# Earlier weight-panel loads and LoRA products in the mixer, and earlier high/low splitting of the projection operands in cross attention

A Trainium2 kernel in raw Bass, reviewed for correctness before it was run.

## The reference

~~~python
import jax, jax.numpy as jnp
from jax import lax
import numpy as np
D_MODEL = 1024
BATCH = 1
SEQ = 1024
DEPTH = 1
CHUNK = 64
N_MEM = 256
RMS_EPS = 1e-6
ATT_HEADS = 16
ATT_KV_HEADS = 2
ATT_HEAD_DIM = 64
ATT_GROUP = ATT_HEADS // ATT_KV_HEADS
ATT_DIM = ATT_HEADS * ATT_HEAD_DIM
KV_DIM = ATT_KV_HEADS * ATT_HEAD_DIM
ATT_WINDOW = 128
WIN_CHUNKS = ATT_WINDOW // CHUNK
BAND = WIN_CHUNKS * CHUNK
NEG_INF = -1e30
RWKV_HEAD = 64
RWKV_HEADS = D_MODEL // RWKV_HEAD
RWKV_DIM = RWKV_HEADS * RWKV_HEAD
LORA_W = 64
LORA_A = 64
LORA_G = 128
RWKV_SHIFT_SIZES = (RWKV_DIM, RWKV_DIM, RWKV_DIM, LORA_W, LORA_A, LORA_G)
RWKV_SHIFT_DIM = 3 * RWKV_DIM + LORA_W + LORA_A + LORA_G
GN_EPS = 64e-5
IN_SIZES = (ATT_DIM, KV_DIM, KV_DIM, RWKV_SHIFT_DIM, D_MODEL, D_MODEL)
D_IN = ATT_DIM + 2 * KV_DIM + RWKV_SHIFT_DIM + 2 * D_MODEL
X_HEADS = 4
X_HEAD_DIM = D_MODEL // X_HEADS
D_FF = 2816
kernel_name = 'hybrid_swa_sinks_rwkv7_macaron_block'
def _split(z, sizes):
    return jnp.split(z, [int(s) for s in np.cumsum(sizes)[:-1]], axis=-1)
def rmsnorm(x, g):
    xf = x.astype(jnp.float32)
    y = xf * lax.rsqrt(jnp.mean(xf * xf, axis=-1, keepdims=True) + RMS_EPS)
    return (y * g.astype(jnp.float32)).astype(x.dtype)
def swiglu(h, w_gate, w_up, w_down):
    return (jax.nn.silu(h @ w_gate) * (h @ w_up)) @ w_down
def token_shift_mix(z, mu):
    prev = jnp.pad(z, ((0, 0), (1, 0), (0, 0)))[:, :-1]
    return z + (prev - z) * mu
def alibi_slopes(n):
    return 2.0 ** (-8.0 * jnp.arange(1, n + 1, dtype=jnp.float32) / n)
def window_gqa_sinks(q, k, v, sinks):
    b, s, _ = q.shape
    nc = s // CHUNK
    pad = BAND - CHUNK
    qc = q.reshape(b, nc, CHUNK, ATT_KV_HEADS, ATT_GROUP, ATT_HEAD_DIM)
    kp = jnp.pad(k, ((0, 0), (pad, 0), (0, 0))).reshape(b, nc + WIN_CHUNKS - 1, CHUNK, ATT_KV_HEADS, ATT_HEAD_DIM)
    vp = jnp.pad(v, ((0, 0), (pad, 0), (0, 0))).reshape(b, nc + WIN_CHUNKS - 1, CHUNK, ATT_KV_HEADS, ATT_HEAD_DIM)
    kb = jnp.concatenate([kp[:, j:j + nc] for j in range(WIN_CHUNKS)], axis=2)
    vb = jnp.concatenate([vp[:, j:j + nc] for j in range(WIN_CHUNKS)], axis=2)
    scores = jnp.einsum('bcqhgd,bckhd->bchgqk', qc, kb).astype(jnp.float32) * (ATT_HEAD_DIM ** -0.5)
    qi = jnp.arange(CHUNK)[:, None]
    kj = jnp.arange(BAND)[None, :]
    dist = jnp.abs(qi + pad - kj).astype(jnp.float32)
    slopes = alibi_slopes(ATT_HEADS).reshape(ATT_KV_HEADS, ATT_GROUP)
    scores = scores - slopes[:, :, None, None] * dist
    key_pos = jnp.arange(nc)[:, None] * CHUNK + jnp.arange(BAND)[None, :] - pad
    scores = jnp.where((key_pos >= 0)[None, :, None, None, None, :], scores, NEG_INF)
    sink = jnp.broadcast_to(sinks.astype(jnp.float32).reshape(ATT_KV_HEADS, ATT_GROUP, 1, 1),
                            scores.shape[:-1] + (1,))
    probs = jax.nn.softmax(jnp.concatenate([scores, sink], axis=-1), axis=-1)[..., :BAND]
    out = jnp.einsum('bchgqk,bckhd->bcqhgd', probs.astype(v.dtype), vb)
    return out.reshape(b, s, ATT_DIM)
def rwkv7_time_mix(zr, zk, zv, uw, ua, ug, w0, w2, a0, a2, g2, k_k, k_a, r_k, ln_w, ln_b):
    b, s, _ = zr.shape
    f32 = jnp.float32
    def heads(t):
        return t.reshape(b, s, RWKV_HEADS, RWKV_HEAD)
    w_log = -jax.nn.softplus(-(w0 + jnp.tanh(uw) @ w2)) - 0.5
    decay = jnp.exp(-jnp.exp(w_log.astype(f32)))
    a = jax.nn.sigmoid(a0 + ua @ a2)
    g = jax.nn.sigmoid(ug) @ g2
    kk = heads(zk * k_k).astype(f32)
    kk = kk / jnp.maximum(jnp.sqrt(jnp.sum(kk * kk, axis=-1, keepdims=True)), 1e-12)
    k = zk * (1 + (a - 1) * k_a)
    r_h, k_h, v_h = heads(zr), heads(k), heads(zv)
    a_h = heads(a).astype(f32)
    seq_in = tuple(jnp.moveaxis(t.astype(f32), 1, 0)
                   for t in (r_h, heads(decay), k_h, v_h, -kk, kk * a_h))
    def step(state, inp):
        r_t, w_t, k_t, v_t, a_t, b_t = inp
        sa = jnp.einsum('bhvk,bhk->bhv', state, a_t)
        state = state * w_t[:, :, None, :] + sa[..., None] * b_t[:, :, None, :] + v_t[..., None] * k_t[:, :, None, :]
        return state, jnp.einsum('bhvk,bhk->bhv', state, r_t)
    s0 = jnp.zeros((b, RWKV_HEADS, RWKV_HEAD, RWKV_HEAD), f32)
    _, y = lax.scan(step, s0, seq_in)
    y = jnp.moveaxis(y, 0, 1)
    mu = jnp.mean(y, axis=-1, keepdims=True)
    var = jnp.mean(jnp.square(y - mu), axis=-1, keepdims=True)
    y = ((y - mu) * lax.rsqrt(var + GN_EPS)).reshape(b, s, RWKV_DIM)
    y = y * ln_w.astype(f32) + ln_b.astype(f32)
    bonus = jnp.sum((r_h * k_h * r_k).astype(f32), axis=-1, keepdims=True) * v_h.astype(f32)
    y = y + bonus.reshape(b, s, RWKV_DIM)
    return (y * g.astype(f32)).astype(zr.dtype)
def memory_cross_attention(h, m, w_cq, w_ckv, w_co):
    b, s, _ = h.shape
    q = (h @ w_cq).reshape(b, s, X_HEADS, X_HEAD_DIM)
    mk, mv = _split(m @ w_ckv, (D_MODEL, D_MODEL))
    mk = mk.reshape(b, -1, X_HEADS, X_HEAD_DIM)
    mv = mv.reshape(b, -1, X_HEADS, X_HEAD_DIM)
    scores = jnp.einsum('bshd,bmhd->bhsm', q, mk).astype(jnp.float32) * (X_HEAD_DIM ** -0.5)
    probs = jax.nn.softmax(scores, axis=-1)
    out = jnp.einsum('bhsm,bmhd->bshd', probs.astype(mv.dtype), mv).reshape(b, s, D_MODEL)
    return out @ w_co
def setup_inputs(seed: int = 0) -> dict:
    key = jax.random.key(seed)
    ks = jax.random.split(key, 32)
    f32 = jnp.float32
    def nrm(k, shape, scale):
        return jax.random.normal(k, shape, f32) * scale
    def gain(k, shape):
        return 1.0 + nrm(k, shape, 0.02)
    L, D = DEPTH, D_MODEL
    return {
        'x': nrm(ks[0], (BATCH, SEQ, D), 1.0),
        'mem': nrm(ks[1], (BATCH, N_MEM, D), 1.0),
        'ffn1_norm': gain(ks[2], (L, D)),
        'ffn1_w_gate': nrm(ks[3], (L, D, D_FF), D ** -0.5),
        'ffn1_w_up': nrm(ks[4], (L, D, D_FF), D ** -0.5),
        'ffn1_w_down': nrm(ks[5], (L, D_FF, D), D_FF ** -0.5),
        'mix_norm': gain(ks[6], (L, D)),
        'w_in': nrm(ks[7], (L, D, D_IN), D ** -0.5),
        'attn_sinks': nrm(ks[8], (L, ATT_HEADS), 0.5),
        'rwkv_mu': jax.random.uniform(ks[9], (L, RWKV_SHIFT_DIM), f32),
        'rwkv_w0': jax.random.uniform(ks[10], (L, RWKV_DIM), f32, -6.0, 0.0),
        'rwkv_w2': nrm(ks[11], (L, LORA_W, RWKV_DIM), 0.1 * LORA_W ** -0.5),
        'rwkv_a0': nrm(ks[12], (L, RWKV_DIM), 0.1),
        'rwkv_a2': nrm(ks[13], (L, LORA_A, RWKV_DIM), LORA_A ** -0.5),
        'rwkv_g2': nrm(ks[14], (L, LORA_G, RWKV_DIM), LORA_G ** -0.5),
        'rwkv_k_k': 0.85 + nrm(ks[15], (L, RWKV_DIM), 0.05),
        'rwkv_k_a': 1.0 + nrm(ks[16], (L, RWKV_DIM), 0.05),
        'rwkv_r_k': nrm(ks[17], (L, RWKV_HEADS, RWKV_HEAD), 0.1),
        'rwkv_ln_w': gain(ks[18], (L, RWKV_DIM)),
        'rwkv_ln_b': nrm(ks[19], (L, RWKV_DIM), 0.02),
        'w_out': nrm(ks[20], (L, D, D), D ** -0.5),
        'cross_norm': gain(ks[21], (L, D)),
        'mem_norm': gain(ks[22], (L, D)),
        'w_cq': nrm(ks[23], (L, D, D), D ** -0.5),
        'w_ckv': nrm(ks[24], (L, D, 2 * D), D ** -0.5),
        'w_co': nrm(ks[25], (L, D, D), D ** -0.5),
        'ffn2_norm': gain(ks[26], (L, D)),
        'ffn2_w_gate': nrm(ks[27], (L, D, D_FF), D ** -0.5),
        'ffn2_w_up': nrm(ks[28], (L, D, D_FF), D ** -0.5),
        'ffn2_w_down': nrm(ks[29], (L, D_FF, D), D_FF ** -0.5),
        'final_norm': gain(ks[30], (D,)),
    }
def reference(x, mem, ffn1_norm, ffn1_w_gate, ffn1_w_up, ffn1_w_down, mix_norm, w_in, attn_sinks,
              rwkv_mu, rwkv_w0, rwkv_w2, rwkv_a0, rwkv_a2, rwkv_g2, rwkv_k_k, rwkv_k_a, rwkv_r_k,
              rwkv_ln_w, rwkv_ln_b, w_out, cross_norm, mem_norm, w_cq, w_ckv, w_co,
              ffn2_norm, ffn2_w_gate, ffn2_w_up, ffn2_w_down, final_norm):
    for l in range(DEPTH):
        x = x + 0.5 * swiglu(rmsnorm(x, ffn1_norm[l]), ffn1_w_gate[l], ffn1_w_up[l], ffn1_w_down[l])
        h = rmsnorm(x, mix_norm[l])
        q, k, v, z_rwkv, gate_a, gate_b = _split(h @ w_in[l], IN_SIZES)
        zr, zk, zv, uw, ua, ug = _split(token_shift_mix(z_rwkv, rwkv_mu[l]), RWKV_SHIFT_SIZES)
        o_a = window_gqa_sinks(q, k, v, attn_sinks[l])
        o_b = rwkv7_time_mix(zr, zk, zv, uw, ua, ug, rwkv_w0[l], rwkv_w2[l], rwkv_a0[l], rwkv_a2[l],
                             rwkv_g2[l], rwkv_k_k[l], rwkv_k_a[l], rwkv_r_k[l], rwkv_ln_w[l], rwkv_ln_b[l])
        merged = jax.nn.sigmoid(gate_a) * o_a + jax.nn.sigmoid(gate_b) * o_b
        x = x + merged @ w_out[l]
        x = x + memory_cross_attention(rmsnorm(x, cross_norm[l]), rmsnorm(mem, mem_norm[l]),
                                       w_cq[l], w_ckv[l], w_co[l])
        x = x + 0.5 * swiglu(rmsnorm(x, ffn2_norm[l]), ffn2_w_gate[l], ffn2_w_up[l], ffn2_w_down[l])
    return rmsnorm(x, final_norm)
_drawn_inputs = setup_inputs
def setup_inputs(seed=0):
    import zlib
    import numpy as np
    out = dict(_drawn_inputs(seed))
    spreads = {}
    factors = {'ffn1_norm': 5.924,
     'mix_norm': 4.68,
     'attn_sinks': 64.0,
     'rwkv_w2': 27.523,
     'rwkv_a0': 5.778,
     'rwkv_k_k': 22.445,
     'rwkv_k_a': 4.031,
     'rwkv_ln_w': 64.0,
     'rwkv_ln_b': 64.0,
     'cross_norm': 8.0,
     'mem_norm': 8.0,
     'ffn2_norm': 30.035,
     'final_norm': 7.686}
    for name, (base, spread) in spreads.items():
        noise = np.random.default_rng([zlib.crc32(name.encode()), seed]).standard_normal(out[name].shape)
        drawn = base * np.exp(spread * noise) if base else spread * noise
        out[name] = __import__('jax').numpy.asarray(drawn.astype(out[name].dtype))
    for name, factor in factors.items():
        out[name] = (out[name] * factor).astype(out[name].dtype)
    return out
~~~

## The kernel before

This version passed the check below.

Parts that the change does not touch are left out, as marked.

~~~python
import concourse.bass as bass
from concourse import mybir
from contextlib import ExitStack
import numpy as np
F32 = mybir.dt.float32
F32R = mybir.dt.float32r
ACT = mybir.ActivationFunctionType
ALU = mybir.AluOpType
AX = mybir.AxisListType
ds = bass.ds
P = 128
SBUF_WORDS = 53000
BASE_WORDS = 10114
D = 1024
KT = D // P
T = 1024
HALF = 512
NF = 2816 // P
CH = 64
NC = HALF // CH
PAIRS = 8
NMEM = 256
MT = NMEM // P
XH = 4
RMS_EPS = 1e-6
GN_EPS = 64e-5
LEVELS = [2, 4, 8, 16, 32]
C_DECAY = -0.5 * float(np.exp(-0.5))
PAR = ["ffn1_norm", "mix_norm", "cross_norm", "mem_norm", "ffn2_norm", "final_norm", "mu_r", "mu_k", "mu_v",
       "w0", "a0", "k_k", "k_a", "r_k", "ln_w", "ln_b", "sink"]
NPAR = len(PAR)
COLS = {"q": 0, "ak": 1024, "av": 1152, "r": 1280, "k": 2304, "v": 3328, "u": 4352, "ug": 4480, "ga": 4608,
# ... lines 33 to 52 left out
def build(nc, d, out, x_spill, m_spill):
    table, where = constants()
    ctx = ExitStack()
    with ctx:
        def sem(name):
            return ctx.enter_context(nc.semaphore(name))
        BASE = BASE_WORDS
        arena = ctx.enter_context(nc.sbuf_tensor("arena", [P, BASE], F32))
        opened = []
        work = [None]
        bank = ctx.enter_context(nc.psum_tensor("bank", [P, 8, 512], F32))
# ... lines 64 to 90 left out
        def open_work(scope):
            work[0] = scope.enter_context(nc.sbuf_tensor(f"work{len(opened)}", [P, SBUF_WORDS - BASE], F32))
# ... lines 93 to 221 left out
        def ffn(done, w_gate, w_up, w_down, norm_name):
            GROUPS = NF // 2
# ... lines 224 to 226 left out
            work[0] = scope.enter_context(nc.sbuf_tensor(f"ffn_work{done}", [P, n_f32], F32))
            raw = [open_ffn(KT, P) for _ in range(3)]
            sg = open_ffn(2, T)
            def two_parts(name, *dims):
                return [scope.enter_context(nc.sbuf_tensor(f"{name}_{part}{done}", [P, *dims], F32R))
# ... lines 232 to 247 left out
            with nc.Block() as block:
# ... lines 249 to 259 left out
                def _(pool):
# ... lines 261 to 266 left out
                    def subtract_low(g, i):
                        pool.wait_ge(s_high, g * 6 + (sp0 + i + 1))
                        nc.gpsimd.tensor_tensor(w[1][:, i], raw[i % 3], w[0][:, i].bitcast(F32),
                                                ALU.subtract).then_inc(s_low, 1)
                    for i in range(3):
                        subtract_low(0, i)
# ... lines 273 to 313 left out
                def _(act):
                    A = nc.scalar.activation
                    def round_high(g, i):
                        act.wait_ge(s_raw[i % 3], g * 32 + (raw0 + i // 3 * 16 + 16))
                        if i < 4:
                            act.wait_ge(s_gu, g * 4 + (u0 + 2 + i // 2 * 2))
                        else:
                            act.wait_ge(s_down, g * 16 + (d0 + 16))
                        A(w[0][:, i], raw[i % 3], ACT.Copy).then_inc(s_high, 1)
                    def activate(g, f):
                        for n in range(2):
# ... lines 325 to 330 left out
                            act.wait_ge(s_down, g * 16 + (d0 + 16))
                            A(a[0][:, f, n * HALF:(n + 1) * HALF], part, ACT.Copy).then_inc(s_ah, 1)
                    def group(g, last):
                        for f in range(2):
# ... lines 335 to 348 left out
                def _(dve):
                    V = nc.vector
                    nrm.dve(dve)
                    with dve.Fori(0, GROUPS) as g:
                        for u in range(4):
# ... lines 354 to 359 left out
                            V.tensor_tensor(a[1][:, f, tok], sg[:, f, tok], a[0][:, f, tok].bitcast(F32),
                                            ALU.subtract).then_inc(s_al, 1)
                        for v in range(16):
                            n, o = v // 8, v % 8
# ... lines 364 to 381 left out
        def shared():
# ... lines 383 to 395 left out
            with nc.Block() as block:
# ... lines 397 to 409 left out
                def _(pool):
                    nc.gpsimd.memset(kd[:, :, 0:CH], 0.0).then_inc(s_pad, 1)
                    nc.gpsimd.memset(vT[:, 0:CH], 0.0).then_inc(s_pad, 1)
                    nc.gpsimd.memset(raw[:, :, 0:1], 0.0).then_inc(s_pad, 1)
                    nrm.pool(pool)
                @block.tensor
                def _(pe):
                    nrm.pe(pe)
                    for j in range(5):
                        pe.wait_ge(s_pan[j], 32 if j < 2 else 16)
                        if j >= 3:
                            pe.wait_ge(s_stored, j - 2)
                        for kt in range(KT):
                            if j == 0:
                                nrm.wait(pe, kt)
                            for n in range(2):
                                last = nc.tensor.matmul(bank[:, 2 * (j % 3) + n, :], panel[j][:, kt],
                                                        hT[:, kt, n * HALF:(n + 1) * HALF],
                                                        start=kt == 0, stop=kt == KT - 1)
                        last.then_inc(s_ready, 1)
                    pe.wait_ge(s_pad, 3)
                    pe.wait_ge(s_stored, 5)
# ... lines 432 to 438 left out
                def _(act):
                    nrm.act(act)
                    dst = [kd[:, 0, CH:], kd[:, 1, CH:], vT[:, CH:], raw[:, 0, 1:], raw[:, 1, 1:]]
                    for j in range(5):
                        act.wait_ge(s_ready, j + 1)
                        b = 2 * (j % 3)
                        nc.scalar.activation(dst[j], bank[:, b:b + 2, :].rearrange("p a b -> p (a b)"),
                                             ACT.Copy).then_inc(s_stored, 1)
                    act.wait_ge(s_mix, 2)
                    nc.scalar.activation(uT[0:CH, :], uT[0:CH, :], ACT.Tanh).then_inc(s_u, 1)
                    act.wait_ge(s_mix, 4)
                    nc.scalar.activation(ugT[:], ugT[:], ACT.Tanh, scale=0.5).then_inc(s_u, 1)
                @block.vector
                def _(dve):
# ... lines 453 to 467 left out
                    dve.wait_ge(s_u, 2)
                    nc.vector.tensor_scalar(ugT[:], ugT[:], 0.5, 0.5, ALU.mult, ALU.add).then_inc(s_u, 1)
                    dve.wait_ge(s_u, 3)
        shared()
        def mixer():
# ... lines 473 to 507 left out
            def S(name):
                if name not in sems:
                    sems[name] = own.enter_context(nc.semaphore(name))
# ... lines 511 to 526 left out
            PROJ = ["k", "r", "v", "q", "ga", "gb"]
            UNITS = 2 * len(PROJ)
# ... lines 529 to 532 left out
            DVE_STEPS = 60
            GROUPS = [slice(0, NC // 2), slice(NC // 2, NC)]
            FILL = [{"scores": 1, "sums": 4, "scale": 2, "probs": 2, "values": 3, "back": 1, "tokens": 1,
# ... lines 536 to 538 left out
            PRE_UNITS = 2
            FIRST_UNIT = [8, UNITS + PRE_UNITS]
# ... lines 541 to 552 left out
            with nc.Block() as block:
                @block.sync
                def _(sp):
# ... lines 556 to 559 left out
                    def load_lora(col):
                        sp.dma_start(lora[0:CH, 0, :], d["w2"][:, ds(col, P)]).then_inc(s_lora, 16)
                        sp.dma_start(lora[CH:P, 1, :], d["a2"][:, ds(col, P)]).then_inc(s_lora, 16)
                        sp.dma_start(lora[:, 2, :], d["g2"][:, ds(col, P)]).then_inc(s_lora, 16)
                    def write_merged(p, h):
                        sp.wait_ge(S("merged_ready"), p * 2 + (h + 1))
                        sp.dma_start(m_spill[:, h * HALF:][:, ds(p * T, HALF)], mrg[h][:]).then_inc(s_mw[h], 16)
                    def load_after(j, col, used):
                        sp.wait_ge(S("proj_ready"), used)
                        load(j, col)
                    sp.wait_ge(s_zero, 1)
                    for j in range(3):
                        load(j, 0)
                    load_lora(0)
                    load_after(3, 0, 2)
                    with sp.Fori(0, PAIRS - 1) as p:
                        load_after(4, p * P, p * UNITS + 4)
                        load_after(5, p * P, p * UNITS + 6)
                        load_after(0, (p + 1) * P, p * UNITS + 8)
                        load_after(1, (p + 1) * P, p * UNITS + 10)
                        load_after(2, (p + 1) * P, p * UNITS + 12)
                        write_merged(p, 0)
                        load_after(3, p * P + P, p * UNITS + 14)
                        sp.wait_ge(S("lora_ready"), p * 2 + 2)
                        load_lora(p * P + P)
                        write_merged(p, 1)
                    load_after(4, (PAIRS - 1) * P, (PAIRS - 1) * UNITS + 4)
                    load_after(5, (PAIRS - 1) * P, (PAIRS - 1) * UNITS + 6)
                    for h in range(2):
                        write_merged(PAIRS - 1, h)
                    for h in range(2):
                        sp.wait_ge(s_mw[h], 16 * PAIRS + 16)
                @block.gpsimd
                def _(pool):
                    G = nc.gpsimd
                    G.memset(lora[:], 0.0).then_inc(s_zero, 1)
                    G.memset(zraw[:, :, 0:1], 0.0).then_inc(s_zero, 1)
                    G.memset(minus_half[:], -0.5).then_inc(s_zero, 1)
                    for t in (q_bd, b_bd, sa_bd, s_bd[0], s_bd[1]):
                        G.memset(t[:], 0.0).then_inc(s_zero, 1)
                    pool.wait_ge(s_zero, 15)
                    with pool.Fori(0, PAIRS) as p:
                        for h in range(2):
                            def wait(name, k=1, j=1):
                                pool.wait_ge(S(name), p * (2 * k) + (h * k + j))
                            for j in range(3):
                                if h == 0:
                                    pool.wait_ge(S("proj_stored"), p * UNITS + (2 + 2 * j + 2))
                                if h == 1 and j == 0:
                                    pool.wait_ge(S("y_stored"), p * 2 + 1)
                                if h == 0 and j == 0:
                                    pool.wait_ge(S("pair_done"), p + 1)
                                G.tensor_tensor(diff[j], zraw[:, j, h * HALF:(h + 1) * HALF],
                                                zraw[:, j, 1 + h * HALF:1 + (h + 1) * HALF],
                                                ALU.subtract).then_inc(S("diff_ready"), 1)
                            wait("kk_sums_stored")
                            G.tensor_tensor(root[:], root_in[:], minus_half[:], ALU.pow).then_inc(S("kk_rooted"), 1)
                            wait("cum_ready")
                            G.tensor_tensor(t1[:], cum[:], ld[:], ALU.subtract).then_inc(S("cum_before_ready"), 1)
                            for n, m in enumerate(LEVELS):
                                if n == 0:
# ... lines 621 to 630 left out
                def _(pe):
# ... lines 632 to 636 left out
                    def big(p, unit, kt):
                        j, n = unit % UNITS // 2, unit % 2
                        if kt == 0:
                            if n == 0:
                                pe.wait_ge(s_slot[j % 3], p * 32 + (unit // UNITS * 32 + j // 3 * 16 + 16))
                            pe.wait_ge(S("proj_stored"), p * UNITS + (unit + 1))
                        last = mm(bank[:, n, :], panel[j % 3][:, kt], hT[:, kt, n * HALF:(n + 1) * HALF],
                                  start=kt == 0, stop=kt == KT - 1)
                        if kt == KT - 1:
                            last.then_inc(S("proj_ready"), 1)
                    def body(p, last_pair):
                        g = p // 4
                        for h in range(2):
                            tok = slice(h * HALF, (h + 1) * HALF)
                            filling = Filling(h, last_pair)
                            def wait(name, k=1, j=1):
                                pe.wait_ge(S(name), p * (2 * k) + (h * k + j))
                            def fill(point):
                                for unit, kt in filling.take(point):
                                    big(p, unit, kt)
                            if h == 0:
                                pe.wait_ge(S("proj_stored"), p * UNITS + 10)
                            for n in range(NC):
                                w0 = (h * NC + n) * CH
                                last = mm(two(2)[:, n, :], q_bd[:, h * NC + n, :],
                                          flat(kd)[:, ds(g * (CH + T) + w0, P)], start=True, stop=True)
                            last.then_inc(S("att_scores_ready"), 1)
                            fill("scores")
                            wait("kk_squared")
                            for n in range(4):
                                last = mm(bank[:, 4, 2 * n:2 * n + 2], t1[:, n * P:(n + 1) * P],
                                          c("bd_ones")[:, ::CH], start=True, stop=True)
                            last.then_inc(S("kk_summed"), 1)
                            if h == 0:
                                pe.wait_ge(s_lora, p * 48 + 48)
                            for n, src in enumerate((uT, uT, ugT)):
                                last = mm(bank[:, 5 + n, :], lora[:, n, :], src[:, tok], start=True, stop=True)
                            last.then_inc(S("lora_ready"), 1)
                            fill("sums")
                            wait("kk_spread")
                            for n in range(4):
                                last = nc.tensor.transpose(bank[:, 4, n * P:(n + 1) * P],
                                                           spread[:, n].rearrange("p a b -> p (a b)"), c("ident"))
                            last.then_inc(S("kk_scale_ready"), 1)
                            fill("scale")
                            wait("att_exp_done")
                            for n in range(NC):
                                last = nc.tensor.transpose(two(2)[:, n, :], prob[:, n, :], c("ident"))
                            last.then_inc(S("probs_transposed"), 1)
                            fill("probs")
                            wait("prob_t_stored")
                            for n in range(NC):
                                last = mm(one(5)[:, n, :], prob_t[:, n, :],
# ... lines 690 to 745 left out
                            wait("rk_ready")
                            mm(bank[:, 7, :], c("bd_ones"), t2[:], start=True, stop=True).then_inc(S("bonus_ready"), 1)
                            def outputs(n):
                                pe.wait_ge(S("s_bd_ready"), p * 17 + (h * NC + n + 1))
# ... lines 750 to 752 left out
                                mm(one(6)[:, n, :], s_bd[n % 2][:], ar[:, n, 1, :], start=False,
                                   stop=True).then_inc(S("y_ready"), 1)
                            wait("xt_bd_ready", 2, 2)
                            for n in range(NC):
                                pe.wait_ge(S("state_ready"), p * 17 + (h * NC + n + 1))
                                mm(bank[:, 2, 0:CH], a_bd[:, n, :], s_st[:], start=True, stop=False)
                                mm(bank[:, 2, 0:CH], lak_bd[:, n, :], v_st[:, n, :], start=False,
                                   stop=True).then_inc(S("p1_ready"), 1)
                                if n > 0:
                                    outputs(n - 1)
                                wait("p1_stored", NC, n + 1)
                                mm(bank[:, 3, 0:CH], xt_bd[:, n, :], p1[:], start=True,
                                   stop=True).then_inc(S("sa_ready"), 1)
                                fill("chunk")
                                wait("sa_stored", NC, n + 1)
                                mm(bank[:, 4, 0:CH], b_tok[:, n, :], sa_st[:], start=True, stop=False)
                                mm(bank[:, 4, 0:CH], k_tok[:, n, :], v_st[:, n, :], start=False,
                                   stop=True).then_inc(S("state_sum_ready"), 1)
                                fill("state")
                            outputs(NC - 1)
                            wait("y_stored")
                            mm(bank[:, 2, :], c("bd_ones"), ld[:], start=True, stop=True).then_inc(S("mean_ready"), 1)
                            fill("mean")
                            wait("yc_squared")
# ... lines 777 to 796 left out
                def _(act):
                    A = nc.scalar.activation
                    def store(p, unit):
                        j, n = unit % UNITS // 2, unit % 2
                        src = bank[:, n, :]
                        tok = slice(n * HALF, (n + 1) * HALF)
                        act.wait_ge(S("proj_ready"), p * UNITS + (unit + 1))
                        if j < 3:
                            if unit == UNITS:
# ... lines 806 to 817 left out
                    def body(p, last_pair):
                        for h in range(2):
# ... lines 820 to 826 left out
                            stores("scores")
                            wait("km_ready")
                            A(t1[:], km[:], ACT.Square, scale=pv("k_k")).then_inc(S("kk_squared"), 1)
                            A(kk[:], km[:], ACT.Copy, scale=pv("k_k")).then_inc(S("kk_unscaled"), 1)
                            if h == 1 and not last_pair:
                                for unit in range(UNITS, FIRST_UNIT[1]):
                                    store(p, unit)
                            wait("lora_ready")
                            A(ld[:], bank[:, 5, :], ACT.Tanh, bias=half[:, 0:1],
                              scale=0.5).then_inc(S("decay_tanh"), 1)
                            A(av[:], bank[:, 6, :], ACT.Tanh, bias=half[:, 1:2], scale=0.5)
                            A(g_out[:], bank[:, 7, :], ACT.Copy, scale=0.5).then_inc(S("lora_stored"), 1)
                            wait("decay_tanh")
                            A(ld[:], ld[:], ACT.Copy, bias=C_DECAY, scale=C_DECAY).then_inc(S("ld_ready"), 1)
                            wait("vm_ready")
                            for e in range(2):
# ... lines 843 to 854 left out
                            wait("probs_transposed")
                            A(flat(prob_t), flat(bank[:, 2:4, :]), ACT.Copy).then_inc(S("prob_t_stored"), 1)
                            stores("probs")
                            stores("values")
# ... lines 859 to 863 left out
                            wait("b_tok_ready")
                            A(flat(b_tok), flat(bank[:, 2:4, :]), ACT.Copy).then_inc(S("b_tok_stored"), 1)
                            wait("a_st_ready")
                            for e in range(2):
# ... lines 868 to 870 left out
                            for e in range(2):
                                A(hs(v_st, e), bd(two(6), e), ACT.Copy)
                            A(flat(v_tok), flat(bank[:, 6:8, :]), ACT.Copy).then_inc(S("v_tok_stored"), 1)
                            stores("tokens")
                            stores("triangles")
                            for n in range(5):
                                if n > 0:
                                    for q in range(2):
                                        wait("xt_transposed", 8, 2 * (n - 1) + q + 1)
                                        A(flat(x_bd[:, GROUPS[q]]), bank[:, 6 + q, :],
                                          ACT.Copy).then_inc(S("x_bd_stored"), 1)
                                stores("level")
                                if n < 4:
                                    for q in range(2):
                                        wait("xt_stored", 8, 2 * n + q + 1)
                                        A(bd(xt_bd, 1, GROUPS[q]), hs(xt_st, 1)[:, GROUPS[q]],
                                          ACT.Copy).then_inc(S("xt_bd_lower_stored"), 1)
                            for n in range(NC):
                                wait("sa_stored", NC, n + 1)
# ... lines 890 to 901 left out
                            wait("y_ready", NC, NC)
                            A(ld[:], bank[:, 6, :], ACT.Copy).then_inc(S("y_stored"), 1)
                            stores("mean")
                            wait("yc_ready")
# ... lines 906 to 918 left out
                def _(dve):
                    V = nc.vector
# ... lines 921 to 928 left out
                    with dve.Fori(0, PAIRS) as p:
# ... lines 930 to 942 left out
                        for h in range(2):
# ... lines 944 to 970 left out
                            V.tensor_tensor(prob[:], prob[:], mx.unsqueeze(2).broadcast_to([P, NC, P]),
                                            ALU.subtract).then_inc(S("att_shifted"), 1)
                            wait("kk_summed")
                            V.tensor_scalar(root_in[:], bank[:, 4, 0:8].rearrange("p (a b) -> p a b", a=4), 1e-24,
# ... lines 975 to 1076 left out
                            if h == 0:
                                dve.wait_ge(S("proj_stored"), p * UNITS + 14)
                            wait("oa_stored")
                            link(V.scalar_tensor_tensor(out=oa[:], in0=gaT[:, tok], scalar=1.0, in1=oa[:],
# ... lines 1081 to 1139 left out
        def cross():
# ... lines 1141 to 1143 left out
            work[0] = scope.enter_context(nc.sbuf_tensor("cross_work", [P, f32_words], F32))
            def two_parts(name, *dims):
                return [scope.enter_context(nc.sbuf_tensor(f"{name}_{part}", [P, *dims], F32R))
# ... lines 1147 to 1170 left out
            s_shigh, s_slow, s_padd = sem("source_high"), sem("source_low"), sem("project_added")
            w_out, w_co, wq, wkv = panels(d["w_out"]), panels(d["w_co"]), panels(d["w_cq"]), panels(d["w_ckv"])
            def flat(t):
                return t.rearrange("p a b -> p (a b)")
            def load(sp, slot, view):
                sp.dma_start(raw[slot][:], view).then_inc(s_pan[slot], 16)
            def round_high(act, slot, k, pair):
                act.wait_ge(s_pan[slot], pair * 16 + 16)
                if not (isinstance(k, int) and k < 2):
                    act.wait_ge(s_ready, k - 1)
                nc.scalar.activation(pw[0][:, slot], raw[slot][:], ACT.Copy).then_inc(s_whigh, 1)
            def subtract_low(pool, slot, k):
                pool.wait_ge(s_whigh, k + 1)
                nc.gpsimd.tensor_tensor(pw[1][:, slot], raw[slot][:], pw[0][:, slot].bitcast(F32),
                                        ALU.subtract).then_inc(s_wlow, 1)
            THREE = ((0, 0), (0, 1), (1, 0))
            with nc.Block() as block:
                @block.sync
                def _(sp):
                    def load_kv(j):
                        sp.dma_start(kv_w[j % 3][:], wkv[:, :, j * P:(j + 1) * P]).then_inc(s_kvw[j % 3], 16)
                    sp.dma_start(mem_rows[:], d["mem"].rearrange("(t p) c -> p t c", p=P)).then_inc(s_in, 16)
                    for j in range(3):
                        load_kv(j)
                    for j in range(2):
                        load(sp, j, w_out[:, :, j * P:(j + 1) * P])
                        sp.dma_start(flat(oT[:, 4 * j:4 * j + 4, :]),
                                     m_spill[:, 4 * j * T:4 * (j + 1) * T]).then_inc(s_merged[j], 16)
                    for j in range(3, 16):
                        sp.wait_ge(s_kv, j - 2)
                        load_kv(j)
# ... lines 1202 to 1215 left out
                        if j >= 6:
                            pe.wait_ge(s_kvs, j - 5)
                        w = kv_w[j % 3]
                        for m in range(1 if j < 8 else MT):
                            for kt in range(KT):
                                if j < 8:
                                    o, lhs, rhs = bank[:, j % 6, 0:NMEM], w[:, kt], memT[:, kt, :]
                                else:
                                    o, lhs, rhs = (bank[:, j % 6, m * P:(m + 1) * P], memT[:, kt, m * P:(m + 1) * P],
                                                   w[:, kt])
                                last = nc.tensor.matmul(o, lhs, rhs, start=kt == 0, stop=kt == KT - 1)
                        last.then_inc(s_kv, 1)
                @block.gpsimd
                def _(pool):
                    nm.pool(pool)
                @block.scalar
                def _(act):
                    act.wait_ge(s_ev, 4)
                    nm.act(act)
                    for j in range(16):
                        act.wait_ge(s_kv, j + 1)
                        src_bank = bank[:, j % 6, 0:NMEM]
                        if j < 8:
                            nc.scalar.activation(kT[:, j, :], src_bank, ACT.Copy).then_inc(s_kvs, 1)
                        else:
                            nc.scalar.activation(v_all[:, :, (j - 8) * P:(j - 7) * P],
                                                 src_bank.rearrange("p (a b) -> p a b", b=P),
                                                 ACT.Copy).then_inc(s_kvs, 1)
                @block.vector
                def _(dve):
                    for g in range(4):
                        dve.wait_ge(s_tr, g + 1)
                        nc.vector.tensor_copy(flat(memT[:, 2 * g:2 * g + 2, :]), bank[:, g, :]).then_inc(s_ev, 1)
                    nm.dve(dve)
                    nm.wait(dve)
            def project(done, w):
                k0 = 16 * done
                with nc.Block() as block:
                    @block.sync
                    def _(sp):
                        for o in range(2, KT):
                            sp.wait_ge(s_wlow, k0 + o - 1)
                            load(sp, o % 2, w[:, :, o * P:(o + 1) * P])
                        if not done:
                            for t in range(2):
                                sp.wait_ge(s_wlow, k0 + KT + t - 1)
                                load(sp, t, wq[:, :, t * P:(t + 1) * P])
                    @block.scalar
                    def _(act):
                        if not done:
                            round_high(act, 0, k0, 0)
                        for kt in range(KT):
                            if not done and kt % 4 == 0:
                                act.wait_ge(s_merged[kt // 4], 16)
                            nc.scalar.activation(src[0][:, kt], oT[:, kt], ACT.Copy).then_inc(s_shigh, 1)
                        for o in range(2 if done else 1, KT):
                            round_high(act, o % 2, k0 + o, k0 // 2 + o // 2)
                    @block.gpsimd
                    def _(pool):
                        if not done:
                            subtract_low(pool, 0, k0)
                        for kt in range(KT):
                            pool.wait_ge(s_shigh, KT * done + kt + 1)
                            nc.gpsimd.tensor_tensor(src[1][:, kt], oT[:, kt], src[0][:, kt].bitcast(F32),
                                                    ALU.subtract).then_inc(s_slow, 1)
                        for o in range(2 if done else 1, KT):
                            subtract_low(pool, o % 2, k0 + o)
                    @block.tensor
                    def _(pe):
                        for o in range(KT):
                            pe.wait_ge(s_wlow, k0 + o + 1)
                            if o >= 4:
                                pe.wait_ge(s_padd, KT * done + o - 3)
                            for kt in range(KT):
                                if o == 0:
                                    pe.wait_ge(s_slow, KT * done + kt + 1)
                                for n in range(2):
                                    for wp, hp in THREE:
                                        last = nc.tensor.matmul(bank[:, 2 * (o % 4) + n, :], pw[wp][:, o % 2, kt],
                                                                src[hp][:, kt, n * HALF:(n + 1) * HALF],
                                                                start=kt + wp + hp == 0,
                                                                stop=kt == KT - 1 and wp == 1)
                            last.then_inc(s_ready, 1)
                    @block.vector
                    def _(dve):
                        if not done:
                            dve.wait_ge(s_x, 16)
                        for o in range(KT):
                            dve.wait_ge(s_ready, k0 + o + 1)
                            nc.vector.tensor_tensor(xT[:, o, :], flat(bank[:, 2 * (o % 4):2 * (o % 4) + 2, :]),
                                                    xT[:, o, :], ALU.add).then_inc(s_padd, 1)
                        dve.wait_ge(s_padd, KT * done + KT)
            project(0, w_out)
            s_qs, s_vs = sem("cross_q_stored"), sem("cross_v_stored")
# ... lines 1310 to 1313 left out
            with nc.Block() as block:
# ... lines 1315 to 1324 left out
                def _(pe):
                    mm = nc.tensor.matmul
                    def project_q(i, t, first):
                        pe.wait_ge(s_wlow, i * 2 + (KT + t + 1))
                        for kt in range(KT):
                            if first:
                                nx.wait(pe, kt if t == 0 else KT - 1)
                            for n in range(2):
                                for wp, hp in THREE:
                                    last = mm(bank[:, 4 + 2 * t + n, :], pw[wp][:, t, kt],
                                              src[hp][:, kt, n * HALF:(n + 1) * HALF], start=kt + wp + hp == 0,
                                              stop=kt == KT - 1 and wp == 1)
                        last.then_inc(s_ready, 1)
                    def head(i, last_head):
                        pe.wait_ge(s_qs, i * 2 + 2)
# ... lines 1340 to 1344 left out
                        last.then_inc(s_sc, 1)
                        pe.wait_ge(s_os, i * 2 + 2)
                        if not last_head:
                            for t in range(2):
# ... lines 1349 to 1364 left out
                            last.then_inc(s_o, 1)
                    nx.pe(pe)
                    for t in range(2):
                        project_q(0, t, True)
                    with pe.Fori(0, XH - 1) as i:
                        head(i, False)
                    head(XH - 1, True)
                @block.gpsimd
                def _(pool):
                    for t in range(2):
                        subtract_low(pool, t, KT + t)
                    nx.pool(pool)
                    with pool.Fori(1, XH + 1) as i:
                        for t in range(2):
                            subtract_low(pool, t, i * 2 + (KT + t))
                @block.scalar
                def _(act):
                    A = nc.scalar.activation
                    def store_q(i, t):
                        act.wait_ge(s_ready, i * 2 + (KT + t + 1))
                        A(qh[:, t, :], flat(bank[:, 4 + 2 * t:6 + 2 * t, :]), ACT.Copy).then_inc(s_qs, 1)
                    def head(i, last_head):
                        A(vh[:], v_all[:, :, ds(i * NMEM, NMEM)], ACT.Copy).then_inc(s_vs, 1)
                        act.wait_ge(s_sh, i + 1)
                        A(flat(prob), flat(prob), ACT.Exp, scale=1.0 / 16).then_inc(s_exp, 1)
                        if not last_head:
                            for t in range(2):
                                store_q(i + 1, t)
                                round_high(act, t, i * 2 + (KT + 4 + t), i + (KT // 2 + 2))
                        for m in range(MT):
                            act.wait_ge(s_pt, i * 2 + (m + 1))
                            A(prob_t[:, m, :], flat(bank[:, 2 * m:2 * m + 2, :]), ACT.Copy).then_inc(s_pts, 1)
                        act.wait_ge(s_o, i * 2 + 2)
                    for t in range(2):
                        round_high(act, t, KT + t, KT // 2)
                    nx.act(act)
                    for t in range(2):
                        store_q(0, t)
                        round_high(act, t, KT + 2 + t, KT // 2 + 1)
                    with act.Fori(0, XH - 1) as i:
                        head(i, False)
                    head(XH - 1, True)
                @block.vector
                def _(dve):
                    V = nc.vector
                    dve.sem_inc(s_os, 2)
                    nx.dve(dve)
                    with dve.Fori(0, XH) as i:
# ... lines 1413 to 1420 left out
                        V.tensor_tensor(prob[:], sc, mx[:].unsqueeze(2).broadcast_to([P, 8, NMEM]),
                                        ALU.subtract).then_inc(s_sh, 1)
                        dve.wait_ge(s_exp, i + 1)
                        link(V.tensor_reduce(den[:], prob[:], AX.X, ALU.add))
# ... lines 1425 to 1427 left out
                        for t in range(2):
                            dve.wait_ge(s_o, i * 2 + (t + 1))
                            V.tensor_scalar(flat(oT[:, ds(i * 2 + t, 1), :]), flat(bank[:, 4 + 2 * t:6 + 2 * t, :]),
                                            1.0, None, ALU.mult).then_inc(s_os, 1)
                    dve.wait_ge(s_os, 2 * XH + 2)
            project(1, w_co)
            scope.close()
# ... lines 1435 to 1437 left out
def kernel(**inputs):
# ... lines 1439 to 1461 left out
    d = {n: nc.dram_tensor(n, v.shape, mybir.dt.from_np(v.dtype), kind="ExternalInput").ap()
         for n, v in arrays.items()}
    out = nc.dram_tensor("out", (T, D), F32, kind="ExternalOutput").ap()
    x_spill = nc.dram_tensor("x_spill", (P, KT * T), F32, kind="Internal").ap()
    m_spill = nc.dram_tensor("m_spill", (P, KT * T), F32, kind="Internal").ap()
# ... lines 1467 to 1470 left out
~~~

## The change

The change removes waits from the critical path in two phases. In the mixer, the gate panels of the next pair are requested during the current pair, and the three LoRA products are issued once `km_ready` arrives, ahead of the key-norm sums. In cross attention, the high/low split of the merged activations and of the first two `w_out` panels moves under the memory K/V projection. Six of the eight attention-output tiles are split during the last head, so `project(1, w_co)` has only two left to split.

~~~diff
--- before.py
+++ after.py
@@ -571,21 +571,21 @@
                     for j in range(3):
                         load(j, 0)
                     load_lora(0)
                     load_after(3, 0, 2)
+                    load_after(4, 0, 4)
+                    load_after(5, 0, 6)
                     with sp.Fori(0, PAIRS - 1) as p:
-                        load_after(4, p * P, p * UNITS + 4)
-                        load_after(5, p * P, p * UNITS + 6)
                         load_after(0, (p + 1) * P, p * UNITS + 8)
                         load_after(1, (p + 1) * P, p * UNITS + 10)
                         load_after(2, (p + 1) * P, p * UNITS + 12)
                         write_merged(p, 0)
                         load_after(3, p * P + P, p * UNITS + 14)
                         sp.wait_ge(S("lora_ready"), p * 2 + 2)
                         load_lora(p * P + P)
+                        load_after(4, p * P + P, p * UNITS + (UNITS + 4))
+                        load_after(5, p * P + P, p * UNITS + (UNITS + 6))
                         write_merged(p, 1)
-                    load_after(4, (PAIRS - 1) * P, (PAIRS - 1) * UNITS + 4)
-                    load_after(5, (PAIRS - 1) * P, (PAIRS - 1) * UNITS + 6)
                     for h in range(2):
                         write_merged(PAIRS - 1, h)
                     for h in range(2):
                         sp.wait_ge(s_mw[h], 16 * PAIRS + 16)
@@ -661,18 +661,19 @@
                                 last = mm(two(2)[:, n, :], q_bd[:, h * NC + n, :],
                                           flat(kd)[:, ds(g * (CH + T) + w0, P)], start=True, stop=True)
                             last.then_inc(S("att_scores_ready"), 1)
                             fill("scores")
+                            wait("km_ready")
+                            if h == 0:
+                                pe.wait_ge(s_lora, p * 48 + 48)
+                            for n, src in enumerate((uT, uT, ugT)):
+                                last = mm(bank[:, 5 + n, :], lora[:, n, :], src[:, tok], start=True, stop=True)
+                            last.then_inc(S("lora_ready"), 1)
                             wait("kk_squared")
                             for n in range(4):
                                 last = mm(bank[:, 4, 2 * n:2 * n + 2], t1[:, n * P:(n + 1) * P],
                                           c("bd_ones")[:, ::CH], start=True, stop=True)
                             last.then_inc(S("kk_summed"), 1)
-                            if h == 0:
-                                pe.wait_ge(s_lora, p * 48 + 48)
-                            for n, src in enumerate((uT, uT, ugT)):
-                                last = mm(bank[:, 5 + n, :], lora[:, n, :], src[:, tok], start=True, stop=True)
-                            last.then_inc(S("lora_ready"), 1)
                             fill("sums")
                             wait("kk_spread")
                             for n in range(4):
                                 last = nc.tensor.transpose(bank[:, 4, n * P:(n + 1) * P],
@@ -1182,8 +1183,15 @@
             def subtract_low(pool, slot, k):
                 pool.wait_ge(s_whigh, k + 1)
                 nc.gpsimd.tensor_tensor(pw[1][:, slot], raw[slot][:], pw[0][:, slot].bitcast(F32),
                                         ALU.subtract).then_inc(s_wlow, 1)
+            def round_source(act, n, kt):
+                nc.scalar.activation(src[0][:, kt], oT[:, kt], ACT.Copy).then_inc(s_shigh, 1)
+            def subtract_source(pool, n, kt):
+                pool.wait_ge(s_shigh, KT * n + kt + 1)
+                nc.gpsimd.tensor_tensor(src[1][:, kt], oT[:, kt], src[0][:, kt].bitcast(F32),
+                                        ALU.subtract).then_inc(s_slow, 1)
+            EARLY = 2 * (XH - 1)
             THREE = ((0, 0), (0, 1), (1, 0))
             with nc.Block() as block:
                 @block.sync
                 def _(sp):
@@ -1227,13 +1235,25 @@
                         last.then_inc(s_kv, 1)
                 @block.gpsimd
                 def _(pool):
                     nm.pool(pool)
+                    subtract_low(pool, 0, 0)
+                    for kt in range(KT):
+                        subtract_source(pool, 0, kt)
+                        if kt == 3:
+                            subtract_low(pool, 1, 1)
                 @block.scalar
                 def _(act):
                     act.wait_ge(s_ev, 4)
                     nm.act(act)
+                    round_high(act, 0, 0, 0)
                     for j in range(16):
+                        if 2 <= j < 2 + KT:
+                            if (j - 2) % 4 == 0:
+                                act.wait_ge(s_merged[(j - 2) // 4], 16)
+                            round_source(act, 0, j - 2)
+                        if j == 6:
+                            round_high(act, 1, 1, 0)
                         act.wait_ge(s_kv, j + 1)
                         src_bank = bank[:, j % 6, 0:NMEM]
                         if j < 8:
                             nc.scalar.activation(kT[:, j, :], src_bank, ACT.Copy).then_inc(s_kvs, 1)
@@ -1261,25 +1281,17 @@
                                 sp.wait_ge(s_wlow, k0 + KT + t - 1)
                                 load(sp, t, wq[:, :, t * P:(t + 1) * P])
                     @block.scalar
                     def _(act):
-                        if not done:
-                            round_high(act, 0, k0, 0)
-                        for kt in range(KT):
-                            if not done and kt % 4 == 0:
-                                act.wait_ge(s_merged[kt // 4], 16)
-                            nc.scalar.activation(src[0][:, kt], oT[:, kt], ACT.Copy).then_inc(s_shigh, 1)
-                        for o in range(2 if done else 1, KT):
+                        for kt in range(EARLY if done else KT, KT):
+                            round_source(act, 1, kt)
+                        for o in range(2, KT):
                             round_high(act, o % 2, k0 + o, k0 // 2 + o // 2)
                     @block.gpsimd
                     def _(pool):
-                        if not done:
-                            subtract_low(pool, 0, k0)
-                        for kt in range(KT):
-                            pool.wait_ge(s_shigh, KT * done + kt + 1)
-                            nc.gpsimd.tensor_tensor(src[1][:, kt], oT[:, kt], src[0][:, kt].bitcast(F32),
-                                                    ALU.subtract).then_inc(s_slow, 1)
-                        for o in range(2 if done else 1, KT):
+                        for kt in range(EARLY if done else KT, KT):
+                            subtract_source(pool, 1, kt)
+                        for o in range(2, KT):
                             subtract_low(pool, o % 2, k0 + o)
                     @block.tensor
                     def _(pe):
                         for o in range(KT):
@@ -1376,8 +1388,10 @@
                     nx.pool(pool)
                     with pool.Fori(1, XH + 1) as i:
                         for t in range(2):
                             subtract_low(pool, t, i * 2 + (KT + t))
+                    for kt in range(EARLY):
+                        subtract_source(pool, 1, kt)
                 @block.scalar
                 def _(act):
                     A = nc.scalar.activation
                     def store_q(i, t):
@@ -1390,8 +1404,13 @@
                         if not last_head:
                             for t in range(2):
                                 store_q(i + 1, t)
                                 round_high(act, t, i * 2 + (KT + 4 + t), i + (KT // 2 + 2))
+                        else:
+                            act.wait_ge(s_ready, KT + 2 * XH)
+                            for kt in range(EARLY):
+                                act.wait_ge(s_os, 2 + kt + 1)
+                                round_source(act, 1, kt)
                         for m in range(MT):
                             act.wait_ge(s_pt, i * 2 + (m + 1))
                             A(prob_t[:, m, :], flat(bank[:, 2 * m:2 * m + 2, :]), ACT.Copy).then_inc(s_pts, 1)
                         act.wait_ge(s_o, i * 2 + 2)
~~~

## The check

The check is the build for the chip, then a run in the instruction-level simulator with its race detector on. The run must end, and the outputs must be finite and agree with the reference within bounds. The ways it can end:

A. it passes
B. a data race: two accesses to the same memory (SBUF, PSUM or DRAM) that nothing orders, a PSUM bank conflict among them
C. a semaphore race: a wait that different increments can meet, or an increment or clear that is not ordered with a wait and can change what the wait sees
D. deadlock or hang: instructions wait on each other for ever, whether the build finds the cycle, the simulator stops, or the run times out
E. NaN or inf turns up in an output or on the way
F. wrong values: finite, but they differ from the reference by more than the check allows
G. a read of memory that was never written or still holds another tile's data, or an access out of bounds
H. the build refuses the kernel: no space, an operand or instruction that the hardware rules do not allow, or a check of the builder such as low-precision accumulation
I. the chip stops the program with an error

## The review, before the run

**`src` and `pw` written in the first cross block (least trust).** ACT now writes `pw[0]` and `src[0]`, and Pool writes `pw[1]` and `src[1]`, while `mem_rows`, `memT`, `kv_w` and the `nm` scratch are live. The allocations are not shown. `two_parts` creates separate F32R tensors, while the memory buffers appear to be F32 views. A rough count leaves about 8,000 words beside the long-lived tensors. The memory buffers with the `nm` scratch need 7,936, which fits if they share space with the per-head buffers. `oT` and `raw` were already loaded in this block, so they are safe.

**First-block counts.** `round_high(act, 0, 0, 0)` and `round_high(act, 1, 1, 0)` wait for `s_pan` 16 and skip `s_ready` because k < 2. `s_whigh` reaches 2, `s_shigh` 8, `s_wlow` 2 and `s_slow` 8. At j = 2 and j = 6 ACT waits for `s_merged[0]` and `s_merged[1]` before reading that half of `oT`. Pool's order (panel 0, sources 0–3, panel 1, sources 4–7) follows what ACT produces, except that ACT produces source 4 just before panel 1. ACT never waits for these Pool results, and SP issues the loads before its first `s_kv` wait. There is no cycle.

**project(0).** `range(KT, KT)` is empty, and panels 2 to 7 follow with `pair = o // 2`. The first new load waits for `s_wlow` ≥ 1, already met. PE still waits for `s_wlow` and `s_slow` before reading.

**Last head.** `s_ready` is 8 from project(0) plus 8 from `project_q`, so `KT + 2 * XH` = 16 means PE no longer reads `src`. `s_os` starts at 2, and tile kt is written at 2 + kt + 1. The largest wait is 8, reached when head 2 ends. ACT has already waited for `s_sh` of head 3, so this cannot block. DVE then writes only `oT` tiles 6 and 7. Pool's `subtract_source(pool, 1, kt)` waits for `s_shigh` 9 to 14, so its `src[1]` writes also come after the last PE read. project(1) splits tiles 6 and 7, and both counters reach 16. PE's waits of 9 to 16 match.

**Panel loads in the mixer.** `UNITS` is 12. Slot 1 alternates j = 1 and j = 4; slot 2 alternates 2 and 5. Load 4 of pair p+1 waits for `proj_ready` 12p+16, which is unit 15, the last reader of j = 1. Load 5 waits for 12p+18, unit 17. `FIRST_UNIT[1]` is 14, so half 1 of pair p runs units 14 to 19. They need loads 1, 2 and 3 of the next pair, all issued earlier in SP order. No unit needs `write_merged(p, 1)`, so placing it after these loads closes no cycle. Trip p = 6 supplies pair 7, giving eight loads each. One load per slot is in flight, so `s_slot` waits remain unambiguous.

**LoRA products in banks 5–7.** PE formerly waited for `kk_squared`, which ACT produces after `km_ready`. DVE's earlier reads of these banks were ordered through the same `km_ready`. The only edge lost is a late ACT read. ACT's bank 6 read is covered by PE's `wait("y_stored")`, and attention results pass to DVE through `oa_stored`. Part of ACT's tail is hidden, but DVE needs its results to merge before the next `km_ready`.

ACT overwrites `ld`, `av` and `g_out` only after its own `km_ready` wait and PE's `lora_ready`. `t1` is still protected by `kk_summed` and `kk_sums_stored`. `lora` is reloaded only after `lora_ready` 2p+2, and PE keeps its `s_lora` wait of 48p+48. `km_ready` uses the count ACT already uses.

**Shapes and numerics.** The same operations run on the same operands and dtypes. No PSUM accumulation flags change, and no new buffer is read before it is written.

Chances: A 74%, B 13%, C 2%, D 4%, E 1%, F 3%, G 1%, H 1%, I 1%.

Forecast: A.

## The result

The version passed the check.

## Which parts matter

Each of these was run through the same check:

- the change without its part at lines 585 to 665 (from `write_merged(p, 1)`) of the kernel before: deadlocked ("DeadlockException: Deadlock detected! / simulate(): machine quiescent with 58 timeline(s) still parked — deadlock: /   core 0 I-1430: parked on SemWait { wait: SyncWait { sync_type: semaphore, id: 156, ant_name: Some("cum_ready"), wait_mode: sem_ge_reg, wait_value: None, wait_reg: Some("Pool_tmp_1425") }, receive_overhead_ns: 35 }")
- the change without its part at lines 1265 to 1281 (from `if not done:`) of the kernel before: failed with a data race ("RaceCondition: Single-core race (core 0) / WRITE(cross_work) without proper synchronization with prior op READ(cross_work) which is Pool instruction #357, but this WRITE is only synchronized with Pool instructions through #356. The current op is SDMA packets on HWDGE queue of SP (qSPDynamicHW) engines 0,1,2,3,4,5,6,7,8,9,10,11,12,13,14,15 (#188 on engine 0). / Prior Instruction I-5714 :  PL TensorTensor wait:S[panel_high]>=1 out=[dt.float32r@panel_low_set:[[2048, 128], [1, 1024]]] in=[dt.float32@cross_work_set+8192:[[22406, 128], [1, 1024]], dt.float32@p")

## Why

The pass rests on counters that stay exact after the work is moved. Two runs with a part left out show what happens when they do not.

**Moved splitting in cross attention.** The first block now issues `subtract_low(pool, 0, 0)` and `subtract_low(pool, 1, 1)`, so `s_wlow` enters project(0) at 2. SP refills slot 0 behind `sp.wait_ge(s_wlow, k0 + o - 1)`, which for o = 2 is 1. That is right only because the old copies in `project` are gone.

The run without the part at lines 1265 to 1281 brings them back: the early work stays and project(0) repeats it. The wait for 1 is then met by the first copy, and SP overwrites `raw[0]` while the repeated subtraction may still read it.

The message fits. The reader is a Pool TensorTensor with "wait:S[panel_high]>=1", which is `k + 1` for k = 0, and the writer is a DMA on SP's queue. Had Pool instruction #357 been the early copy, the wait for 1 would have covered it. The race is therefore on the repeat.

**Last head.** ACT may overwrite `src[0]` only after PE's last `project_q`. `act.wait_ge(s_ready, KT + 2 * XH)` asks for 16: 8 from project(0) and 8 from four heads of two products. `act.wait_ge(s_os, 2 + kt + 1)` asks for at most 8, which is the start value 2 plus six tiles from heads 0 to 2.

Pool writes `src[1]` after `s_shigh` 9 to 14, so it follows the same PE reads. The `s_ready` wait adds no order of its own here: ACT has already waited for 16 in `store_q(3, 1)` during head 2, so a smaller target would not expose the matmuls (not run). An `EARLY` of 8 would make ACT wait for tiles 6 and 7, which need that head's own `prob_t` stores later in ACT's order: a deadlock (not run).

**Gate panels.** Load 4 of pair p+1 waits for 12p + 16 and load 5 for 12p + 18. Those counts close units 15 and 17, the last readers of j = 1 and j = 2 in those slots. Pair 0's loads precede the loop and trip p = 6 supplies pair 7, so each slot still receives two loads per pair.

**LoRA products.** The part at lines 585 to 665 holds the new loop loads, the removal of the two trailing loads, and the inserted products. By line count, the deletion of the old products at lines 670 to 674 stays. That reduced version therefore has no `lora_ready` increment at all.

In code order, ACT reaches `wait("lora_ready")` before it writes `ld`. Pool reaches `wait("cum_ready")` after `kk_rooted`, and then subtracts `ld` from `cum`. PE, the only source of `lora_ready` in the code shown, no longer raises it. ACT waits for PE, and Pool waits for `cum`, which appears to come from `ld`; the lines that form it are left out. Pool's stop at "cum_ready" agrees.

The reduced version would also starve pairs 1 to 6 of panels 4 and 5, so it has a second reason to stop.

**What is not settled.** Neither run removes one wait alone. No run shows that `wait("km_ready")` is needed, or that it alone orders banks 5 to 7 after the previous half's reads; some of those lines are left out. For the complete version only the clean race check covers this. Neither run measures time, so no speed gain is shown.

## On a chip

By the PSUM page of the Trainium skill, two engines on the same bank and quadrant at once raise an error and can give wrong data on the chip. The LoRA products now enter banks 5 to 7 earlier, and part of the code that orders this is left out above, so the simulator's clean result is the main evidence there. Nothing shown runs this version on a chip or measures its speed.

## The review in hindsight

The forecast was right. The deciding step was counting each moved increment against its waits: `s_wlow` 2 and `s_slow` 8 leaving the first block, empty `range(KT, KT)` loops in project(0), and 16 for `KT + 2 * XH`. The run that restored the old copies raced behind SP's wait on the first of these, `s_wlow`.

The review noted of the first new load that it "waits for `s_wlow` ≥ 1, already met" and moved on. That was safe because both early subtractions lie in an earlier block and are not repeated. The review did not say that deleting the old copies is what keeps this wait meaningful.

The LoRA paragraph is the weakest. "Part of ACT's tail is hidden" is honest, but the rest of that sentence, that DVE needs ACT's results before the next `km_ready`, is inferred rather than quoted. The pass agrees with it and no run tests it alone. The place named least trusted, `src` and `pw` in the first block, raised no race; the failing run's message also lists the low panel in its own `panel_low` tensor, apart from `cross_work`.

## What to carry to other kernels

When counted work moves to an earlier block, check that the old copy is deleted. The run that kept both let a DMA pass a wait that the first copy had already met, and nothing ordered its write to the buffer after the repeated read.

When an increment moves within an engine's program, check that exactly one copy remains: the run that dropped the moved products lost their only signal and stopped.

Recount every later wait on the same semaphore from its new starting value.
